# A change to a kernel

A Trainium2 kernel in raw Bass. Each change is traced through the code before it is run; then its result is given, and at the end why.

## The inputs

From the reference program:

~~~python
D_MODEL = 1024
BATCH = 1
SEQ = 512
DEPTH = 2
SSM_GROUP = 16
N_GROUPS = D_MODEL // SSM_GROUP
SSM_STATE = 64
N_HEADS = 16
HEAD_DIM = D_MODEL // N_HEADS
ATTN_DIM = N_HEADS * HEAD_DIM
D_FF = 4 * D_MODEL
Q_BLOCK = 128
N_A_LAYERS = DEPTH // 2
N_B_LAYERS = DEPTH - N_A_LAYERS
RMS_EPS = 1e-6
DT_MIN = 1e-3
DT_MAX = 1e-1
DEPTH_2 = 1
MEM_LEN = 256
DIFF_HEADS = 8
DIFF_HEAD_DIM = 64
DIFF_V_DIM = 2 * DIFF_HEAD_DIM
DIFF_QK_WIDTH = DIFF_HEADS * 2 * DIFF_HEAD_DIM
DIFF_WIDTH = DIFF_HEADS * DIFF_V_DIM
CONV_WIDTH = D_MODEL
CONV_K = 3
MEM_HEADS = 4
MEM_HEAD_DIM = 256
MEM_WIDTH = MEM_HEADS * MEM_HEAD_DIM
N_BRANCH = 3
D_FF_2 = 4 * D_MODEL
NORM_EPS = 1e-6
MASK_VALUE = -1e30
SPLIT_SIZES = (DIFF_QK_WIDTH, DIFF_QK_WIDTH, DIFF_WIDTH, 3 * CONV_WIDTH, MEM_WIDTH, N_BRANCH * D_MODEL)
SPLIT_POINTS = tuple(int(v) for v in np.cumsum(SPLIT_SIZES)[:-1])
PROJ_WIDTH = int(sum(SPLIT_SIZES))
_drawn_inputs = setup_inputs
def setup_inputs(seed=0):
    out = dict(first_inputs(seed))
    for name, value in second_inputs(seed + 1).items():
        if name != "x":
            out[name + "_2"] = value
    return out
def setup_inputs(seed=0):
    import zlib
    import numpy as np
    out = dict(_drawn_inputs(seed))
    spreads = {}
    factors = {'ssm_a_re': 64.0,
     'norm_mem_g_2': 8.0,
     'q_norm_g_2': 6.577,
     'k_norm_g_2': 6.163,
     'lam_k1_2': 2.997,
     'lam_q2_2': 24.141,
     'lam_k2_2': 64.0,
     'subln_g_2': 11.855,
     'mq_norm_g_2': 8.0,
     'mk_norm_g_2': 8.0,
     'norm_mlp_g_2': 3.802}
    for name, (base, spread) in spreads.items():
        noise = np.random.default_rng([zlib.crc32(name.encode()), seed]).standard_normal(out[name].shape)
        drawn = base * np.exp(spread * noise) if base else spread * noise
        out[name] = __import__('jax').numpy.asarray(drawn.astype(out[name].dtype))
    for name, factor in factors.items():
        out[name] = (out[name] * factor).astype(out[name].dtype)
    return out
~~~

## The kernel

This version passes the check below. Parts that the changes do not touch are left out, as marked.

~~~python
import math
from contextlib import ExitStack
import numpy as np
import concourse.bass as bass
from concourse import mybir
F32 = mybir.dt.float32
F32R = mybir.dt.float32r
ACT = mybir.ActivationFunctionType
ALU = mybir.AluOpType
AX = mybir.AxisListType
P = 128
D = 1024
L = 512
KC = D // P
TB = L // P
DFF = 4 * D
QUARTERS = DFF // D
EPS = 1e-6
G = 64
GC = 16
NS = 64
CH = P // GC
NK = L // CH
GB = 8
BATCHES = G // GB
# ... lines 26 to 30 left out
HD = 64
DH = 8
MH = 4
ML = 256
MB = ML // P
STAGES = [("glu", 16)]
for _m in ("mlp1", "mlp2", "mlp3"):
    if _m == "mlp2":
# ... lines 39 to 45 stand in the diff
for _n, _c in STAGES:
# ... lines 47 to 52 stand in the diff
PERS = [D, 256, 128]
# ... lines 54 to 56 left out
        self.at, self.idx, self.it, self.body = at, idx, it, body
    def done(self, d=0):
        n = self.at + d + 1
        return n if self.it is None else self.it * self.body + n
# ... lines 61 to 63 left out
    def chunk(self, per=1):
        n = self.idx // per
        return n if self.it is None else self.it * (self.body // per) + n
# ... lines 67 to 69 left out
    def up(self, sem, by=1):
        self.n[sem] = self.n.get(sem, 0) + by
        return self.now(sem)
    def now(self, sem, d=0):
        n = self.n.get(sem, 0) + d
        return n if self.it is None or not self.per.get(sem) else self.it * self.per[sem] + n
def loop(eng, cnt, times, per):
    before = {s: cnt.n.get(s, 0) for s in per}
# ... lines 78 to 84 left out
def slabs(eng, cnt, name, per, body=4, peel=0):
    first, count = FIRST[name], COUNT[name]
# ... lines 87 to 98 left out
def two_blocks(nc, a):
    ctx = ExitStack()
    base = 16512
    KB = 1024
    def at(name, off, shape, dt=F32):
        return nc.alloc_sbuf_tensor_at(name, [P] + list(shape), dt, offset=base + off)
    R = at("resid", 0, [KC, L])
    raw = at("w_raw", 16 * KB, [RAW, D])
    WH = at("w_hi", 32 * KB, [2, D], F32R)
    WL = at("w_lo", 40 * KB, [2, D], F32R)
    M = at("merged", 48 * KB, [KC, L])
    P1, P2, P3, P4 = (64 + 32 * i for i in range(4))
    XH, XL = at("x_hi", P1 * KB, [KC, L], F32R), at("x_lo", (P1 + 16) * KB, [KC, L], F32R)
    AH, AL = at("a_hi", P2 * KB, [KC, L], F32R), at("a_lo", (P2 + 16) * KB, [KC, L], F32R)
    QH, QL = at("q_hi", P3 * KB, [KC, L], F32R), at("q_lo", (P3 + 16) * KB, [KC, L], F32R)
    KH, KL = at("k_hi", P4 * KB, [KC, L], F32R), at("k_lo", (P4 + 16) * KB, [KC, L], F32R)
# ... lines 115 to 127 left out
    D_PL, D_PH = at("dif_pl", 53 * KB, [NE], F32R), at("dif_ph", 58 * KB, [NE], F32R)
# ... lines 129 to 139 stand in the diff
        so += nbytes
        assert so <= 192 * KB, so
        return at(name, so - nbytes, shape, dt)
    U = ss("ssm_u", G * NK * 4, [G, NK])
    V = ss("ssm_v", G * NK * 4, [G, NK])
    S = ss("ssm_s", G * NK * 4, [G, NK])
    soS = so - G * NK * 4
    Bre, Bim = (at(n, soS + i * G * GC * 4, [G, GC]) for i, n in enumerate(("b_re", "b_im")))
# ... lines 148 to 153 stand in the diff
    KP = ss("ssm_kp", 2 * GB * (2 * CH - 1) * GC * 4, [2, GB, 2 * CH - 1, GC])
# ... lines 155 to 166 left out
    so = 192 * KB
# ... lines 168 to 175 left out
    RB = sm("rms", [L])
    T, T2, SQ, ACC, PSQ = (sm(n, [L]) for n in ("t", "t2", "sq", "acc", "psq"))
    VAL = at("val", (P2 + 28) * KB, [L])
    ident = sm("ident", [P])
    onesd = sm("ones", [P])
    bo64 = sm("ones64", [P])
    bo16 = PSQ[:, 0:P]
    maskr, identr = sm("mask_r", [P], F32R), sm("ident_r", [P], F32R)
    VECT, COLT = sm("vecs", [len(VECS), KC]), sm("cols", [len(COLS)])
    vec = {n: VECT[:, i, :] for i, n in enumerate(VECS)}
    col = {n: COLT[:, i:i + 1] for i, n in enumerate(COLS)}
    lamv = at("lam_v", (P4 + 31) * KB, [4 * HD])
    mx, sums, rs = sm("mx", [2, TB]), sm("sums", [2, TB]), sm("rs", [2, TB])
    lam2, nlam, epsc = sm("lam2", [2]), sm("nlam", [1]), sm("epsc", [len(PERS) + 1])
    vec["final_mix"] = sm("final_mix", [KC])[:]
    MBUF = (T, VAL, at("val2", (P2 + 24) * KB, [L]), at("val3", (P2 + 30) * KB, [L]))
# ... lines 192 to 197 stand in the diff
        for i, n in enumerate(names.split()):
# ... lines 199 to 201 left out
    with ctx:
        LIN = [pb("lin0"), pb("lin1")]
        SCP = ctx.enter_context(nc.psum_tensor("sc", [P, 2 * 512], F32))
        SC = [SCP[:, 0:512], SCP[:, 512:1024], pb("sc2")]
        CS = [SC[0][:, 0:P], SC[2][:, 0:2 * P], SC[0][:, P:L], SC[1][:]]
        BANKS = ((3,), (2, 0), (1,))
        TRP = ctx.enter_context(nc.psum_tensor("tr", [P, 2 * 512], F32))
        TR = [TRP[:, 0:512], TRP[:, 512:1024], pb("tr2")]
        AUX = TR[2]
        MS = [SC[qb // 2][:, qb % 2 * ML:(qb % 2 + 1) * ML] for qb in range(TB)]
        MO = (SC[2], TR[2])
        XTP, YTP = (LIN[i][:].rearrange("p (j g) -> p j g", j=CH) for i in range(2))
        TW = SCP[:].rearrange("p (g j c) -> p g j c", g=GB, j=CH)
# ... lines 215 to 221 stand in the diff
        s_raw = [sem(f"raw_full{i}") for i in range(RAW)]
        s_hi, s_lo = sem("w_hi_done"), sem("w_lo_done")
        s_used, s_evac = sem("slab_used"), sem("slab_evac")
        s_x, s_hid = sem("x_ready"), sem("hid_ready")
        s_t, s_h = sem("t_ready"), sem("h_ready")
        s_step, s_astep, s_pstep = sem("dve_step"), sem("act_step"), sem("pool_step")
        s_in = [sem(f"in{i}") for i in range(7)]
        s_out = sem("out_written")
        s_ss, s_ms, s_v, s_rt = sem("sumsq_ready"), sem("meansq_ready"), sem("var_ready"), sem("root_ready")
        s_sig, s_sq, s_tp = sem("sig_ready"), sem("square_ready"), sem("transposed")
# ... lines 232 to 236 left out
        s_ph, s_pl, s_o, s_oh = sem("probs_hi"), sem("probs_lo"), sem("attn_out"), sem("attn_hi")
        s_tab, s_b0, s_cl, s_wt, s_wtt, s_wi = (sem(n) for n in ("tables_ready", "b0_ready", "cl_ready", "wt_ready", "wt_transposed", "wi_ready"))
        s_k, s_kp, s_vk, s_vr, s_yk = (sem(n) for n in ("kernels_done", "kp_ready", "inflow_done", "inflow_read", "within_done"))
        s_mt = [sem(f"mt_full{i}") for i in range(2)]
        s_u, s_usq, s_usum = (sem(n) for n in ("u_ready", "u_squares", "u_sum"))
        s_pow, s_xt, s_kd = (sem(n) for n in ("powers_ready", "power_tables", "kp_d_added"))
        s_mid, s_state, s_y2, s_z = (sem(n) for n in ("block_states_ready", "states_ready", "y2_done", "z_ready"))
# ... lines 244 to 249 stand in the diff
        block = ctx.enter_context(nc.Block())
# ... lines 251 to 258 left out
        def _(sp):
            def load(slot, slab, full):
# ... lines 261 to 275 stand in the diff
                             a["z"][h * D // ZP:(h + 1) * D // ZP].rearrange("(n p) t -> p n t", p=P)).then_inc(s_zb[h], 16)
            for h in range(ZP):
                sp.wait_ge(s_z, (h + 1) * BATCHES // ZP)
# ... lines 279 to 316 left out
        def _(pe):
# ... lines 318 to 337 left out
            def chunks(n=KC, per=1):
                x0 = c.now(s_x)
                c.up(s_x, n)
                return lambda k: x0 + per * (k + 1)
            def stage(name, xh, xl, cols=L, ready=None, norm=False, mid=None, mid_at=3):
                first = ready is not None
                second = None
                for sl in slabs(pe, c, name, {}, peel=int(first)):
                    if second is not None:
                        linear(sl, xh, xl, cols, second, None, 2)
                    else:
# ... lines 349 to 364 stand in the diff
                    last = nc.tensor.transpose(TRP[:, g * P:(g + 1) * P], WT[:, g, :, :].rearrange("p j c -> p (j c)"), ident[:])
# ... lines 366 to 381 stand in the diff
                if b:
# ... lines 383 to 386 left out
                                            CL[:, at_g, :, :].rearrange("p j c -> p (j c)"), start=True, stop=True)
# ... lines 388 to 393 stand in the diff
                last.then_inc(s_yk, 1)
            pe.wait_ge(s_b0, 2)
            def keep_clock(bank, n):
                for _ in range(n):
                    nc.tensor.matmul(bank[:], ident[:], U[:, 0:GB, :].rearrange("p g k -> p (g k)"), start=True, stop=True)
# ... lines 399 to 406 left out
                last.then_inc(s_y2, 1)
# ... lines 408 to 425 stand in the diff
            keep_clock(WB[7], 1)
# ... lines 427 to 641 left out
            def mixed(name, xh, xl):
                for sl in slabs(pe, c, name, {}, peel=1):
                    if sl.idx % 2 == 0:
                        linear(sl, XH, XL)
                    else:
                        if sl.idx == 1:
# ... lines 648 to 676 stand in the diff
                if h + 1 < MH:
# ... lines 678 to 690 left out
                for j in range(2):
                    cols = slice((2 * h + j) * P, (2 * h + j + 1) * P)
                    for kb in range(MB):
                        nc.tensor.matmul(MO[j][:], MVH[:, kb, cols], M_PH[:, kb, :], start=(kb == 0), stop=False)
# ... lines 695 to 702 stand in the diff
            c = Counts()
            def split_hi(sl):
                if sl.at + 2 >= NSLAB: return
                b, r = (sl.at + 2) % 2, (sl.at + 2) % RAW
                act.wait_ge(s_raw[r], sl.raw_full(2))
                if sl.at >= 0:
                    act.wait_ge(s_used, sl.done())
                nc.scalar.activation(WH[:, b, :], raw[:, r, :], ACT.Copy).then_inc(s_hi, 1)
            def f32(ap):
                return ap.bitcast(F32)
            def hi(dst, src, scale=1.0):
                nc.scalar.activation(dst, src, ACT.Copy, scale=scale).then_inc(s_h, 1)
# ... lines 715 to 719 left out
            def root_and_half_square(y, ms, t, per):
                root(y, ms, per)
                act.wait_ge(s_rt, c.now(s_rt))
# ... lines 723 to 734 stand in the diff
            nc.scalar.activation(SA["er"], SA["zr"], ACT.Exp).then_inc(s_astep, 1)
            act.wait_ge(s_v, c.up(s_v))
            nc.scalar.activation(SA["sin"], SA["th"], ACT.Sin).then_inc(s_astep, 1)
            nc.scalar.activation(SA["cos"], SA["ph"], ACT.Sin).then_inc(s_astep, 1)
# ... lines 739 to 745 stand in the diff
                j = slice(first, first + CH)
                nc.scalar.activation(x[top], LR[top, j, :], ACT.Copy).then_inc(s_xt, 1)
# ... lines 748 to 760 stand in the diff
                    act.wait_ge(s_vk, b - 1)
                for j in range(2):
# ... lines 763 to 773 stand in the diff
                if b >= 2:
                    act.wait_ge(s_mt[b % 2], 16 * CH * (b // 2))
                for j in range(2):
                    nc.scalar.activation(KP[0:GC, b % 2, 4 * j:4 * j + 4, CH - 1:, :].rearrange("p g j c -> p g (j c)"),
# ... lines 778 to 787 stand in the diff
                    nc.scalar.activation(Y[:, b * GB:(b + 1) * GB, :].rearrange("p g k -> p (g k)"), WB[b][:], ACT.Gelu_apprx_tanh).then_inc(s_z, 1)
                act.wait_ge(s_z, (h + 1) * BATCHES // ZP)
# ... lines 790 to 805 left out
            def row(t, n):
                return t[:, bass.ds(n, 1), :].rearrange("p a t -> p (a t)") if not isinstance(n, int) else t[:, n, :]
# ... lines 808 to 814 stand in the diff
                    n = sl.chunk(2)
                    act.wait_ge(s_used, sl.done())
# ... lines 817 to 841 left out
            def keys(name, dst, blocks=TB, behind=None):
                for sl in slabs(act, c, name, {s_tp: 4}, peel=int(behind is not None)):
                    split_hi(sl)
                    if behind is not None and sl.idx == 0:
                        behind()
                    act.wait_ge(s_tp, c.up(s_tp))
                    hi(dst[:, 0:blocks, bass.ds(sl.chunk() * P, P)], TR[0][:, 0:blocks * P].rearrange("p (b d) -> p b d", b=blocks))
# ... lines 849 to 978 left out
            def mixed(name, b):
                for sl in slabs(act, c, name, {s_mg: 2}):
                    split_hi(sl)
                    if sl.idx % 2 == 0:
                        act.wait_ge(s_evac, sl.done())
                        nc.scalar.activation(SQ[:], T[:], ACT.Sigmoid, bias=gain(b, sl.chunk(2))).then_inc(s_sig, 1)
                    else:
                        c.up(s_mg)
# ... lines 987 to 1007 stand in the diff
                for kb in range(MB):
                    nc.scalar.activation(M_PH[:, kb, :], TR[kb][:], ACT.Copy).then_inc(s_ph, 1)
                if h + 1 < MH:
                    mem_exps()
# ... lines 1012 to 1025 stand in the diff
        def _(dve):
            c = Counts()
            TT, STT, TS = nc.vector.tensor_tensor, nc.vector.scalar_tensor_tensor, nc.vector.tensor_scalar
            def after(ins):
                ins.then_inc(s_step, 1)
                dve.wait_ge(s_step, c.up(s_step))
            def f32(ap):
                return ap.bitcast(F32)
            def split_lo(sl):
                if sl.at + 2 >= NSLAB: return
                b, r = (sl.at + 2) % 2, (sl.at + 2) % RAW
                dve.wait_ge(s_hi, sl.done(2))
                TT(WL[:, b, :], raw[:, r, :], f32(WH[:, b, :]), ALU.subtract).then_inc(s_lo, 1)
            def lo(dst, src, h, ready, scale=1.0):
                dve.wait_ge(s_h, c.up(s_h))
                STT(out=dst, in0=src, scalar=scale, in1=f32(h), op0=ALU.mult, op1=ALU.subtract).then_inc(ready, 1)
                c.up(ready)
            def row(t, n):
                return t[:, bass.ds(n, 1), :].rearrange("p a t -> p (a t)") if not isinstance(n, int) else t[:, n, :]
            def gain(name, n):
                v = vec[name]
                return v[:, bass.ds(n, 1)] if not isinstance(n, int) else v[:, n:n + 1]
            def split_read():
                dve.wait_ge(s_x, c.now(s_x))
# ... lines 1050 to 1052 left out
            def refine(y, ms, t, eps):
                after(STT(out=t, in0=y, scalar=-0.5, in1=y, op0=ALU.mult, op1=ALU.mult))
                after(STT(out=t, in0=ms, scalar=eps, in1=t, op0=ALU.add, op1=ALU.mult))
                after(STT(out=y, in0=t, scalar=1.5, in1=y, op0=ALU.add, op1=ALU.mult))
# ... lines 1057 to 1092 left out
            after(TT(A_["s1"], A_["t0"], A_["t1"], ALU.add))
# ... lines 1094 to 1100 stand in the diff
                shape = [P, n, G]
# ... lines 1102 to 1236 left out
            def keys(name, rb, h, l, cols=L, blocks=TB, behind=None):
                for sl in slabs(dve, c, name, {s_h: 4, s_x: 4}, peel=int(behind is not None)):
                    dve.wait_ge(s_used, sl.done())
                    TT((T, T2)[sl.idx % 2][:, 0:cols], LIN[sl.at % 2][:, 0:cols], rb, ALU.mult).then_inc(s_evac, 1)
                    split_lo(sl)
                    if behind is not None and sl.idx == 0:
                        behind()
                    s = bass.ds(sl.chunk() * P, P)
                    lo(l[:, 0:blocks, s], TR[0][:, 0:cols].rearrange("p (b d) -> p b d", b=blocks), h[:, 0:blocks, s], s_x)
# ... lines 1246 to 1468 left out
            def mixed(name, first=False):
                per = {s_sig: 2, s_mg: 2}
                for sl in slabs(dve, c, name, per):
# ... lines 1472 to 1485 left out
                    TT(T2[:], LIN[sl.at % 2][:], SQ[:], ALU.mult).then_inc(s_evac, 1)
                    split_lo(sl)
                    dve.wait_ge(s_evac, sl.done())
# ... lines 1489 to 1500 stand in the diff
                        dve.wait_ge(s_sc, c.up(s_sc))
# ... lines 1502 to 1509 left out
            def mem_probs():
                dve.wait_ge(s_e, c.up(s_e, TB))
# ... lines 1512 to 1518 stand in the diff
                mem_gate(2 * h)
# ... lines 1520 to 1525 left out
# ... lines 1526 to 1532 stand in the diff
                dve.wait_ge(s_used, sl.done())
                dve.wait_ge(s_sig, c.up(s_sig))
                if n:
                    dve.wait_ge(s_mg, c.now(s_mg))
                TT(T2[:], LIN[sl.at % 2][:], MG[n][:], ALU.mult).then_inc(s_evac, 1)
                split_lo(sl)
                dve.wait_ge(s_evac, sl.done())
# ... lines 1540 to 1546 stand in the diff
        @block.gpsimd
        def _(pool):
            c = Counts()
            g_ = nc.gpsimd
            def after(ins):
                ins.then_inc(s_pstep, 1)
                pool.wait_ge(s_pstep, c.up(s_pstep))
# ... lines 1554 to 1575 left out
# ... lines 1576 to 1581 stand in the diff
                    return (t[:, :, b * GB:(b + 1) * GB].rearrange("p j g -> p g j").unsqueeze(3)
# ... lines 1583 to 1630 left out
def kernel(**inputs):
# ... lines 1632 to 1635 left out
    def cols(w):
        return w.reshape(KC, P, -1, P).transpose(2, 1, 0, 3).reshape(-1, P, D)
    def weave(*parts):
        return np.stack(parts, axis=1).reshape(-1, P, D)
    def mlp(w1, w2):
        up, down = cols(w1), [cols(w2[q * D:(q + 1) * D]) for q in range(QUARTERS)]
# ... lines 1642 to 1648 left out
    part = [win[i * KC:(i + 1) * KC] for i in range(10)]
    w = np.concatenate(
        [weave(glu[0:KC], glu[KC:])] + mlp(x["mlp_w1"][0], x["mlp_w2"][0])
# ... lines 1652 to 1658 stand in the diff
# ... lines 1659 to 1661 left out
    vecs = dict(mlp0=x["mlp_norm"][0], mix1=x["mix_norm"][1], kv=x["kv_norm"], mlp1=x["mlp_norm"][1],
                final=x["final_norm"], mix_2=x["norm_mix_g_2"][0], memg=x["norm_mem_g_2"][0],
                mlp_2=x["norm_mlp_g_2"][0], cw0=x["conv_w_2"][0, 0], cw1=x["conv_w_2"][0, 1], cw2=x["conv_w_2"][0, 2],
                bg0=bg[0:D], bg1=bg[D:2 * D], bg2=bg[2 * D:])
# ... lines 1666 to 1669 left out
    mq, mk = x["mq_norm_g_2"][0], x["mk_norm_g_2"][0]
# ... lines 1671 to 1681 left out
    ssm_s = np.concatenate([logdt, twice(x["ssm_a_re"][0]), twice(x["ssm_a_im"][0]), g0, skip], axis=1)
    xs = x["x"][0]
# ... lines 1684 to 1690 stand in the diff
        vecs=np.stack([feat(vecs[n]) for n in VECS], axis=1), cols=np.stack([colsd[n] for n in COLS], axis=1),
        lamv=np.broadcast_to(lamv[None, :], (P, 4 * HD)),
        mem=x["mem_2"][0].T.reshape(KC, P, ML).transpose(1, 0, 2))
# ... lines 1694 to 1699 stand in the diff
    return r.results[0]["out"].transpose(2, 1, 0).reshape(1, L, D)
~~~

## The check

Each version is built for the chip and then run in the instruction-level simulator with its race detector on. The run must end, and the outputs must be finite and agree with the reference within bounds. A version can fail by a data race, a semaphore race, a deadlock, NaN or inf, wrong values, a read of memory that it has not written, or a refusal by the build. The simulator fills memory that was never written with NaN and refuses most reads of bytes that still belong to an earlier tile.

## Change 1, to the kernel above

~~~diff
--- before.py
+++ after.py
@@ -39,7 +39,7 @@
         STAGES += [("fox_f", 1), ("fox_qkv", 24), ("fox_o", 8)]
     if _m == "mlp3":
         STAGES += [("dif_q", 8), ("dif_k", 8), ("dif_v", 8), ("conv", 24), ("dif_o", 16), ("conv_o", 16),
-                   ("mem_k", 8), ("mem_v", 8), ("mem_q", 8), ("mem_g", 8), ("mem_o", 8), ("merge_o", 8)]
+                   ("mem_q", 8), ("mem_g", 8), ("mem_o", 8), ("merge_o", 8)]
     STAGES += [(_m + ".up0", 8), (_m + ".up1", 8), (_m + ".down0", 8), (_m + ".up2", 8), (_m + ".down1", 8),
                (_m + ".up3", 8), (_m + ".down2", 8), (_m + ".down3", 8)]
 FIRST, COUNT, NSLAB = {}, dict(STAGES), 0
@@ -47,6 +47,7 @@
     FIRST[_n] = NSLAB
     NSLAB += _c
 RAW = 4
+MEM_SLABS, MEM_PAIRS, MEM_ROWS = 16, 8, 4
 VECS = ["mlp0", "mix1", "kv", "mlp1", "final", "mix_2", "memg", "mlp_2", "cw0", "cw1", "cw2", "bg0", "bg1", "bg2"]
 COLS = ["bf", "qg", "kg", "sub", "mq0", "mq1", "mk0", "mk1", "sgn"]
 E_OFF = [P * n * (n + 1) // 2 for n in range(TB)]
@@ -129,11 +130,11 @@
     CU, CY = at("conv_u", P4 * KB, [KC, L]), at("conv_y", (P4 + 16) * KB, [KC, L])
     XQ, XQG = at("x_sq", P2 * KB, [KC, L]), at("x_gain_sq", (P2 + 16) * KB, [KC, L])
     MX = at("mem_x", P2 * KB, [KC, ML])
-    MXH, MXL = at("mem_xh", (P2 + 8) * KB, [KC, ML], F32R), at("mem_xl", (P2 + 16) * KB, [KC, ML], F32R)
+    KR, VR = at("mem_k_raw", (P2 + 8) * KB, [KC, ML]), at("mem_v_raw", (P2 + 16) * KB, [MB, D])
     M_E = at("mem_e", (P2 + 8) * KB, [TB, ML])
     M_PH, M_PL = at("mem_ph", (P2 + 16) * KB, [MB, L], F32R), at("mem_pl", (P2 + 20) * KB, [MB, L], F32R)
-    MKH, MKL = at("mk_hi", P4 * KB, [KC, ML], F32R), at("mk_lo", (P4 + 8) * KB, [KC, ML], F32R)
-    MVH, MVL = at("mv_hi", (P4 + 16) * KB, [MB, D], F32R), at("mv_lo", (P4 + 24) * KB, [MB, D], F32R)
+    MKH, MKL = at("mk_hi", P3 * KB, [KC, ML], F32R), at("mk_lo", (P3 + 8) * KB, [KC, ML], F32R)
+    MVH, MVL = at("mv_hi", (P3 + 16) * KB, [MB, D], F32R), at("mv_lo", (P3 + 24) * KB, [MB, D], F32R)
     so = 48 * KB
     def ss(name, nbytes, shape, dt=F32):
         nonlocal so
@@ -148,6 +149,8 @@
     Cre, Cim, B0, DK = (at(n, i * G * GC * 4, [G, GC]) for i, n in enumerate(("c_re", "c_im", "b_0", "d_diag")))
     CL = ss("ssm_cl", G * CH * GC * 4, [G, CH, GC])
     Y = ss("ssm_y", G * NK * 4, [G, NK])
+    USQ = at("ssm_usq", so - 3 * G * NK * 4, [G, NK])
+    ME, MST = at("mem_early", so - 8 * KB, [KC, ML]), at("mem_stage", so - 16 * KB, [MEM_ROWS, 2 * ML])
     WT = at("ssm_wt", 32 * KB, [GB, CH, GC])
     WI = [at("ssm_wi0", 36 * KB, [GB, P]), at("ssm_wi1", 44 * KB, [GB, P])]
     MT = at("ssm_mt", 40 * KB, [2, GB, P])
@@ -192,6 +195,9 @@
     MG = [at(f"mem_gate{i}", (P2 + off) * KB, [L]) for i, off in enumerate((0, 2, 4, 6, 12, 14, 24, 30))]
     MRB = at("mem_rms", (P2 + 26) * KB, [ML])
     MSQ = at("mem_sq", (P2 + 27) * KB, [ML])
+    MT2, KACC = at("mem_t", P2 * KB, [ML]), at("mem_acc", (P2 + 1) * KB, [ML])
+    KSQ = at("mem_k_sq", (P2 + 2) * KB, [2 * ML])
+    KEYR, KEYT = at("key_rms", (P2 + 28) * KB, [MB]), at("key_t", (P2 + 28) * KB + 32, [MB])
     SA = {}
     for tile, names in ((T2, "logdt are aim gain skip dt er zr"), (SQ, "th ph sin cos n den"),
                         (ACC, "t0 t1 wr wi s1 s2 s3 num"), (T, "w_si_r w_si_i skip_g rms_a root")):
@@ -215,7 +221,9 @@
         for i, n in enumerate("fr fi var rms".split()):
             SA[n] = SC[2][:, i * G:(i + 1) * G]
         TBA = SCP[:].rearrange("p (g c) -> p g c", c=GC)
-        IN = (SC[2], TR[2])
+        IN = SC[2]
+        KEYM = TR[1][:, 0:MB * HD].rearrange("p (b c) -> p b c", b=MB)[:, :, 0]
+        MB_OF = [TR[0], TR[1], TR[0], TR[2], TR[2], SC[2], TR[2], SC[1]]
         WB = (LIN[0], LIN[1], TR[0], TR[1], SC[2], TR[2], SC[0], SC[1])
         def sem(name):
             return ctx.enter_context(nc.semaphore(name))
@@ -244,6 +252,12 @@
         s_zd, s_zb = ([sem(f"{n}{i}") for i in range(ZP)] for n in ("z_dram", "zb_full"))
         s_mg = sem("merged_ready")
         s_memin = sem("mem_in")
+        s_cols, s_me, s_mex = sem("cols_in"), sem("mem_early_in"), sem("mem_scaled")
+        s_mw = [sem(f"mem_w{i}") for i in range(RAW)]
+        s_mu, s_mread, s_mst, s_kvr = sem("mem_slab_used"), sem("mem_pair_read"), sem("mem_stored"), sem("mem_kv_raw_in")
+        s_keym, s_keyr, s_krt, s_kt, s_ksq, s_km, s_kroot, s_kn, s_khi, s_vhi, s_mkv = (sem(n) for n in (
+            "key_means", "key_root", "key_rms_ready", "mem_k_scaled", "mem_k_squared", "mem_k_means", "mem_k_root",
+            "mem_k_normed", "mem_k_hi", "mem_v_hi", "mem_kv_ready"))
         s_xq, s_xsum, s_xcomb = sem("x_squared"), sem("x_sums_ready"), sem("x_sums_combined")
         s_gfm, s_rnorm = sem("final_mix_ready"), sem("resid_normed")
         maskf = RB[:, 0:P]
@@ -261,15 +275,38 @@
                 sp.dma_start(raw[:, slot, :], a["w"][bass.ds(slab, 1), :, :].rearrange("a p n -> (a p) n")).then_inc(full, 16)
             sp.wait_ge(s_in[0], 16)
             sp.dma_start(U[:], a["x_a"]).then_inc(s_in[6], 16)
+            sp.dma_start(ME[:], a["mem"]).then_inc(s_me, 16)
             sp.wait_ge(s_in[5], 48)
-            for s in range(RAW):
+            def mem_load(i):
+                if i >= RAW:
+                    sp.wait_ge(s_mu, i - RAW + 1)
+                sp.dma_start(raw[:, i % RAW, :], a["w_mem"][i]).then_inc(s_mw[i % RAW], 16)
+            def mem_store(p):
+                sp.wait_ge(s_mread, p + 1)
+                sp.dma_start(a["kv"][p], MST[:, p % MEM_ROWS, :]).then_inc(s_mst, 16)
+            def weights(s):
+                sp.wait_ge(s_mu, MEM_SLABS - RAW + s + 1)
                 load(s, s, s_raw[s])
+            for i in range(RAW):
+                mem_load(i)
+            for p in range(MEM_PAIRS - 3):
+                for i in range(2):
+                    mem_load(RAW + 2 * p + i)
+                mem_store(p)
             for b in range(BATCHES):
+                if b == 4:
+                    for i in range(2):
+                        mem_load(MEM_SLABS - 2 + i)
+                    mem_store(MEM_PAIRS - 3)
                 sp.wait_ge(s_kd, b + 1)
                 if b >= 2:
                     sp.wait_ge(s_yk, b - 1)
                 for j in range(CH):
                     toeplitz_rows(sp, b, j)
+            for p in range(2):
+                mem_store(MEM_PAIRS - 2 + p)
+                for i in range(2):
+                    weights(2 * p + i)
             def z_load(h):
                 sp.wait_ge(s_zd[h], 16 * CH)
                 sp.dma_start(ZB[:, h * KC // ZP:(h + 1) * KC // ZP, :],
@@ -349,16 +386,44 @@
                         linear(sl, xh, xl, cols, mid if first else None, ready if first else None, mid_at)
                     second = mean_square if first and norm else None
                     first = False
+            mem_at = [0]
+            def memory(n):
+                for i in range(mem_at[0], mem_at[0] + n):
+                    slab, k = divmod(i, KC)
+                    pair, half = divmod(slab, 2)
+                    bank = MB_OF[pair]
+                    if k == 0:
+                        pe.wait_ge(s_mw[slab % RAW], 16 * (slab // RAW + 1))
+                        if half == 0 and bank in MB_OF[:pair]:
+                            pe.wait_ge(s_mread, pair)
+                    if slab < MEM_SLABS // 2:
+                        last = nc.tensor.matmul(bank[:, half * ML:(half + 1) * ML], raw[:, slab % RAW, k * P:(k + 1) * P], ME[:, k, :],
+                                                start=(k == 0), stop=(k == KC - 1))
+                    else:
+                        for j in range(2 * k, 2 * k + 2):
+                            mb, ch = divmod(j, KC)
+                            o = mb * ML + half * P
+                            last = nc.tensor.matmul(bank[:, o:o + P], ME[:, ch, mb * P:(mb + 1) * P], raw[:, slab % RAW, ch * P:(ch + 1) * P],
+                                                    start=(ch == 0), stop=(ch == KC - 1))
+                    if k == KC - 1:
+                        last.then_inc(s_mu, 1)
+                mem_at[0] += n
             pe.wait_ge(s_const, 1)
             for h in range(2):
                 pe.wait_ge(s_usq, h + 1)
                 for b in range(h * BATCHES // 2, (h + 1) * BATCHES // 2):
-                    last = nc.tensor.matmul(AUX[:], bo16, Y[:, b * GB:(b + 1) * GB, :].rearrange("p g k -> p (g k)"),
+                    last = nc.tensor.matmul(AUX[:], bo16, USQ[:, b * GB:(b + 1) * GB, :].rearrange("p g k -> p (g k)"),
                                             start=(b == 0), stop=(b == BATCHES - 1))
             last.then_inc(s_usum, 1)
+            pe.wait_ge(s_mex, KC)
+            memory(48)
+            pe.wait_ge(s_v, 3)
+            memory(16)
             pe.wait_ge(s_u, 1)
             def transposes(b):
                 pe.wait_ge(s_wt, b + 1)
+                if b == 0:
+                    pe.wait_ge(s_mread, 3)
                 if b:
                     pe.wait_ge(s_wi, 2 * b)
                 for g in range(GB):
@@ -366,16 +431,18 @@
                 last.then_inc(s_wtt, 1)
             def inflow(b):
                 pe.wait_ge(s_wi, 2 * (b + 1))
-                if b >= 2:
-                    pe.wait_ge(s_vr, b - 1)
+                if b:
+                    pe.wait_ge(s_vr, b)
                 for g in range(GB):
-                    last = nc.tensor.matmul(IN[b % 2][:, g * NK:(g + 1) * NK], WI[b % 2][:, g, :], U[:, b * GB + g, :],
+                    last = nc.tensor.matmul(IN[:, g * NK:(g + 1) * NK], WI[b % 2][:, g, :], U[:, b * GB + g, :],
                                             start=True, stop=True)
                 last.then_inc(s_vk, 1)
             transposes(0)
             for b in range(1, BATCHES):
                 transposes(b)
+                memory(2)
                 inflow(b - 1)
+            memory(2)
             inflow(BATCHES - 1)
             def kernels(b):
                 pe.wait_ge(s_cl, b + 1)
@@ -388,6 +455,8 @@
                 last.then_inc(s_k, 1)
             def within(b):
                 pe.wait_ge(s_mt[b % 2], 16 * CH * (b // 2 + 1))
+                if WB[b] in MB_OF:
+                    pe.wait_ge(s_mread, max(p for p in range(MEM_PAIRS) if MB_OF[p] is WB[b]) + 1)
                 for g in range(GB):
                     last = nc.tensor.matmul(WB[b][:, g * NK:(g + 1) * NK], MT[:, b % 2, g, :], U[:, b * GB + g, :],
                                             start=(g == 0), stop=False)
@@ -408,18 +477,19 @@
             kernels(0)
             kernels(1)
             pe.wait_ge(s_vr, BATCHES)
-            keep_clock(WB[5], 4)
-            for b in range(BATCHES - 2):
+            memory(8)
+            for b, n in enumerate((4, 4, 5, 5, 6, 0)):
                 kernels(b + 2)
-                if b:
-                    keep_clock(WB[5], 1)
+                memory(n)
                 within(b)
             pe.wait_ge(s_kp, 2 * BATCHES)
+            memory(6)
             pe.wait_ge(s_mid, 1)
-            keep_clock(WB[7], 5)
+            memory(10)
             for b in range(2):
                 outflow(b)
             within(6)
+            pe.wait_ge(s_mread, MEM_PAIRS)
             keep_clock(WB[7], 4)
             for b in range(2, 6):
                 outflow(b)
@@ -648,29 +718,43 @@
                             pe.wait_ge(s_x, c.now(s_x))
                         linear(sl, xh, xl)
             mixed("dif_o", QH, QL)
-            c.up(s_x, KC)
             mean_square(ML)
-            mixed("conv_o", KH, KL)
+            for mb in range(MB):
+                last = nc.tensor.matmul(TR[1][:, mb * HD:(mb + 1) * HD], ACC[:, mb * P:(mb + 1) * P], onesd[:, 0:HD],
+                                        start=(mb == 0), stop=(mb == MB - 1))
+            last.then_inc(s_keym, 1)
+            def key_means():
+                pe.wait_ge(s_ksq, c.up(s_ksq))
+                for j in range(2):
+                    last = nc.tensor.matmul(AUX[:, 0:ML], onesd[:], KSQ[:, j * ML:(j + 1) * ML], start=(j == 0), stop=(j == 1))
+                last.then_inc(s_km, 1)
+            def conv_out():
+                for sl in slabs(pe, c, "conv_o", {s_ksq: 1}):
+                    if sl.idx % 2 == 0:
+                        linear(sl, XH, XL, mid=key_means if sl.idx % 4 == 2 else None)
+                    else:
+                        if sl.idx == 1:
+                            pe.wait_ge(s_x, c.now(s_x))
+                        linear(sl, KH, KL)
+            conv_out()
             def mem_scores(h):
                 for qb in range(TB):
                     q = slice(qb * P, (qb + 1) * P)
                     for j in range(2):
                         ch = 2 * h + j
-                        nc.tensor.matmul(MS[qb], QH[:, ch, q], MKH[:, ch, :], start=(j == 0), stop=False)
-                        nc.tensor.matmul(MS[qb], QH[:, ch, q], MKL[:, ch, :], start=False, stop=False)
-                        last = nc.tensor.matmul(MS[qb], QL[:, ch, q], MKH[:, ch, :], start=False, stop=(j == 1))
+                        nc.tensor.matmul(MS[qb], KH[:, ch, q], MKH[:, ch, :], start=(j == 0), stop=False)
+                        nc.tensor.matmul(MS[qb], KH[:, ch, q], MKL[:, ch, :], start=False, stop=False)
+                        last = nc.tensor.matmul(MS[qb], KL[:, ch, q], MKH[:, ch, :], start=False, stop=(j == 1))
                     if qb % 2:
                         last.then_inc(s_sc, 1)
             def mem_gate(i, mid=None):
                 linear(Slab(FIRST["mem_g"] + i, i, None, 0), XH, XL, mid=mid)
-            tail = head_norm("mem_k", onesd, MXH, MXL, ML, 2)
-            c.up(s_x, KC)
-            tail = to_keys("mem_v", MXH, MXL, ML, MB, first=tail)
             mem_x0 = c.now(s_x)
             def first_mem_scores():
                 pe.wait_ge(s_x, mem_x0 + 2)
+                pe.wait_ge(s_mkv, 4 * MH)
                 mem_scores(0)
-            tail = head_norm("mem_q", onesd, XH, XL, L, 2, first=tail, before_last=first_mem_scores)
+            tail = head_norm("mem_q", onesd, XH, XL, L, 2, before_last=first_mem_scores)
             for h in range(MH):
                 mem_gate(2 * h, tail if h == 0 else None)
                 pe.wait_ge(s_e, c.up(s_e, TB))
@@ -695,8 +779,8 @@
                         nc.tensor.matmul(MO[j][:], MVH[:, kb, cols], M_PL[:, kb, :], start=False, stop=False)
                         last = nc.tensor.matmul(MO[j][:], MVL[:, kb, cols], M_PH[:, kb, :], start=False, stop=(kb == MB - 1))
                     last.then_inc(s_o, 1)
-            stage("mem_o", QH, QL, ready=chunks())
-            stage("merge_o", KH, KL, ready=chunks())
+            stage("mem_o", KH, KL, ready=chunks())
+            stage("merge_o", QH, QL, ready=chunks())
             mlp("mlp3")
         @block.scalar
         def _(act):
@@ -723,12 +807,12 @@
                 nc.scalar.activation(t, y, ACT.Square, scale=0.5 ** 0.5).then_inc(s_rt, 1)
                 c.up(s_rt)
             act.dma_start(T2[:, 0:5 * G], a["ssm_s"]).then_inc(s_in[0], 16)
+            act.dma_start(COLT[:], a["cols"]).then_inc(s_cols, 16)
             for dst, name in ((Bre, "b_re"), (Bim, "b_im"), (GR, "gain_r")):
                 act.dma_start(dst[:], a[name]).then_inc(s_in[5], 16)
+            act.dma_start(VECT[:], a["vecs"]).then_inc(s_in[2], 16)
             for dst, name in ((Cre, "c_re"), (Cim, "c_im")):
                 act.dma_start(dst[:], a[name]).then_inc(s_in[4], 16)
-            act.dma_start(VECT[:], a["vecs"]).then_inc(s_in[2], 16)
-            act.dma_start(COLT[:], a["cols"]).then_inc(s_in[2], 16)
             act.wait_ge(s_in[0], 16)
             nc.scalar.activation(SA["dt"], SA["logdt"], ACT.Exp).then_inc(s_astep, 1)
             act.wait_ge(s_v, c.up(s_v))
@@ -739,7 +823,16 @@
             act.wait_ge(s_in[6], 16)
             for h in range(2):
                 g = slice(h * G // 2, (h + 1) * G // 2)
-                nc.scalar.activation(Y[:, g, :], U[:, g, :], ACT.Square).then_inc(s_usq, 1)
+                nc.scalar.activation(USQ[:, g, :], U[:, g, :], ACT.Square).then_inc(s_usq, 1)
+            act.wait_ge(s_in[2], 16)
+            act.wait_ge(s_me, 16)
+            for k in range(KC):
+                nc.scalar.activation(ME[:, k, :], ME[:, k, :], ACT.Copy, scale=vec["memg"][:, k:k + 1]).then_inc(s_mex, 1)
+            def mem_read(p):
+                act.wait_ge(s_mu, 2 * (p + 1))
+                if p >= MEM_ROWS:
+                    act.wait_ge(s_mst, 16 * (p - MEM_ROWS + 1))
+                nc.scalar.activation(MST[:, p % MEM_ROWS, :], MB_OF[p][:], ACT.Copy).then_inc(s_mread, 1)
             top, bot = slice(0, NS), slice(NS, P)
             act.wait_ge(s_pow, 1)
             for first, x, y in ((0, XT, YT), (1, XTP, YTP)):
@@ -748,13 +841,17 @@
                 nc.scalar.activation(x[bot], LI[bot, j, :], ACT.Copy).then_inc(s_xt, 1)
                 nc.scalar.activation(y[top], LI[top, j, :], ACT.Copy, scale=-1.0).then_inc(s_xt, 1)
                 nc.scalar.activation(y[bot], LR[bot, j, :], ACT.Copy).then_inc(s_xt, 1)
+            mem_read(0)
             root(SA["rms_a"], SA["var"], D, s_v)
             act.wait_ge(s_rt, c.now(s_rt))
             nc.scalar.activation(SA["rms"], SA["rms_a"], ACT.Copy).then_inc(s_rt, 1)
             c.up(s_rt)
+            mem_read(1)
             act.wait_ge(s_tab, 1)
             for half, src in ((slice(0, NS), BBr), (slice(NS, P), BBi)):
                 nc.scalar.activation(B0[half], src[half], ACT.Copy).then_inc(s_b0, 1)
+            mem_read(2)
+            mem_read(3)
             def inflow_weights(b):
                 act.wait_ge(s_wtt, b + 1)
                 if b >= 2:
@@ -763,11 +860,12 @@
                     nc.scalar.activation(WI[b % 2][:, 4 * j:4 * j + 4, :].rearrange("p g n -> p (g n)"), TR[j][:], ACT.Copy).then_inc(s_wi, 1)
             def inflow_read(b):
                 act.wait_ge(s_vk, b + 1)
-                nc.scalar.activation(V[:, b * GB:(b + 1) * GB, :].rearrange("p g k -> p (g k)"), IN[b % 2][:], ACT.Copy).then_inc(s_vr, 1)
+                nc.scalar.activation(V[:, b * GB:(b + 1) * GB, :].rearrange("p g k -> p (g k)"), IN[:], ACT.Copy).then_inc(s_vr, 1)
             inflow_weights(0)
             for b in range(1, BATCHES):
                 inflow_weights(b)
                 inflow_read(b - 1)
+            mem_read(4)
             inflow_read(BATCHES - 1)
             def kernels(b):
                 act.wait_ge(s_k, b + 1)
@@ -778,10 +876,14 @@
                                          SC[j][0:GC, :].rearrange("p (g n) -> p g n", g=4), ACT.Copy).then_inc(s_kp, 1)
             for b in range(BATCHES):
                 kernels(b)
+                if b in (3, 6):
+                    mem_read(5 + b // 6)
             act.wait_ge(s_kd, BATCHES)
             for i in range(2):
                 act.wait_ge(s_mt[i], 16 * CH * BATCHES // 2)
             act.dma_start(R[:], a["x_b"]).then_inc(s_in[1], 16)
+            mem_read(MEM_PAIRS - 1)
+            act.wait_ge(s_mst, 16 * MEM_PAIRS)
             def gelus(h):
                 for b in range(h * BATCHES // ZP, (h + 1) * BATCHES // ZP):
                     act.wait_ge(s_y2, b + 1)
@@ -808,7 +910,6 @@
             def gain(name, n):
                 v = vec[name]
                 return v[:, bass.ds(n, 1)] if not isinstance(n, int) else v[:, n:n + 1]
-            act.wait_ge(s_in[2], 32)
             for sl in slabs(act, c, "glu", {s_t: 2}, peel=1):
                 split_hi(sl)
                 if sl.idx % 2:
@@ -987,21 +1088,44 @@
             act.wait_ge(s_evac, FIRST["conv"] + COUNT["conv"])
             act.wait_ge(s_o, c.now(s_o))
             act.dma_start(MX[:], a["mem"]).then_inc(s_memin, 16)
+            for h in range(MH):
+                act.dma_start(KR[:, 2 * h:2 * h + 2, :].rearrange("p j m -> p (j m)"), a["kv"][h]).then_inc(s_kvr, 16)
+                act.dma_start(VR[:, :, 2 * h * P:2 * (h + 1) * P], a["kv"][MH + h].rearrange("p (b d) -> p b d", b=MB)).then_inc(s_kvr, 16)
             mixed("dif_o", "bg0")
-            act.wait_ge(s_memin, 16)
-            for n in range(KC):
-                hi(MXH[:, n, :], MX[:, n, :], vec["memg"][:, n:n + 1])
             root(MRB[:], AUX[:, 0:ML])
-            mixed("conv_o", "bg1")
-            head_norm("mem_k", MKH, MBUF, ML, 2, 2 * P)
-            keys("mem_v", MVH, MB)
+            act.wait_ge(s_keym, 1)
+            nc.scalar.activation(KEYR[:], KEYM, ACT.Abs_reciprocal_sqrt, bias=epsc[:, 0:1]).then_inc(s_keyr, 1)
+            def heads(t, n):
+                return t[:, bass.ds(n * 2, 2), :].rearrange("p j m -> p (j m)") if not isinstance(n, int) else t[:, 2 * n:2 * n + 2, :].rearrange("p j m -> p (j m)")
+            def conv_out():
+                act.wait_ge(s_krt, 1)
+                for sl in slabs(act, c, "conv_o", {s_kt: 1, s_km: 1, s_kn: 1}):
+                    split_hi(sl)
+                    h = sl.chunk(4)
+                    if sl.idx % 2 == 0:
+                        act.wait_ge(s_evac, sl.done())
+                        nc.scalar.activation(SQ[:], T[:], ACT.Sigmoid, bias=gain("bg1", sl.chunk(2))).then_inc(s_sig, 1)
+                    if sl.idx % 4 == 0:
+                        act.wait_ge(s_kt, c.up(s_kt))
+                        nc.scalar.activation(KSQ[:], heads(KR, h), ACT.Square).then_inc(s_ksq, 1)
+                    if sl.idx % 4 == 1:
+                        for mb in range(MB):
+                            v = bass.ds(h * 2 * P, 2 * P) if not isinstance(h, int) else slice(2 * h * P, 2 * (h + 1) * P)
+                            nc.scalar.activation(MVH[:, mb, v], VR[:, mb, v], ACT.Copy, scale=KEYR[:, mb:mb + 1]).then_inc(s_vhi, 1)
+                    if sl.idx % 4 == 2:
+                        act.wait_ge(s_km, c.up(s_km))
+                        nc.scalar.activation(KACC[:], AUX[:, 0:ML], ACT.Abs_reciprocal_sqrt, bias=epsc[:, 1:2]).then_inc(s_kroot, 1)
+                    if sl.idx % 4 == 3:
+                        act.wait_ge(s_kn, c.up(s_kn))
+                        nc.scalar.activation(heads(MKH, h), heads(KR, h), ACT.Copy).then_inc(s_khi, 1)
+            conv_out()
             def mem_exps():
                 for qb in range(TB):
                     if qb % 2 == 0:
                         act.wait_ge(s_mx, c.up(s_mx))
                     nc.scalar.activation(M_E[:, qb, :], MS[qb], ACT.Exp,
                                          bias=mx[:, 0, qb:qb + 1], accum_out=sums[:, 0, qb:qb + 1]).then_inc(s_e, 1)
-            head_norm("mem_q", QH, MBUF, L, 2, 2 * P, mem_exps)
+            head_norm("mem_q", KH, MBUF, L, 2, 2 * P, mem_exps)
             for h in range(MH):
                 split_hi(Slab(FIRST["mem_g"] + 2 * h, 2 * h, None, 0))
                 act.wait_ge(s_tp, c.up(s_tp))
@@ -1012,14 +1136,14 @@
                 split_hi(Slab(FIRST["mem_g"] + 2 * h + 1, 2 * h + 1, None, 0))
                 for j in range(2):
                     act.wait_ge(s_o, c.up(s_o))
-                    nc.scalar.activation(QH[:, 2 * h + j, :], MO[j][:], ACT.Copy).then_inc(s_oh, 1)
+                    nc.scalar.activation(KH[:, 2 * h + j, :], MO[j][:], ACT.Copy).then_inc(s_oh, 1)
             act.wait_ge(s_evac, FIRST["mem_g"] + COUNT["mem_g"])
             for n in range(KC):
                 nc.scalar.activation(MG[n][:], MG[n][:], ACT.Sigmoid, bias=gain("bg2", n)).then_inc(s_sig, 1)
             for n in range(KC):
                 split_hi(Slab(FIRST["mem_o"] + n, n, None, 0))
                 act.wait_ge(s_mg, c.up(s_mg))
-                hi(KH[:, n, :], M[:, n, :])
+                hi(QH[:, n, :], M[:, n, :])
             residual_hi("merge_o", "mlp_2")
             mlp("mlp3", ())
         @block.vector
@@ -1094,7 +1218,7 @@
             after(TT(A_["t0"], LI[:, 1, :], A_["are"], ALU.mult))
             after(TT(A_["t1"], A_["num"], A_["aim"], ALU.mult))
             after(TT(A_["s2"], A_["t0"], A_["t1"], ALU.subtract))
-            dve.wait_ge(s_in[2], 32)
+            dve.wait_ge(s_cols, 16)
             after(STT(out=A_["fr"], in0=A_["s1"], scalar=col["sgn"], in1=A_["den"], op0=ALU.mult, op1=ALU.mult))
             after(STT(out=A_["fi"], in0=A_["s2"], scalar=col["sgn"], in1=A_["den"], op0=ALU.mult, op1=ALU.mult))
             for n in (1, 2, 4):
@@ -1489,12 +1613,49 @@
                     TT(row(M, n), row(M, n), T2[:], ALU.add).then_inc(s_mg, 1)
                     c.up(s_mg)
             mixed("dif_o", first=True)
-            for n in range(KC):
-                lo(MXL[:, n, :], MX[:, n, :], MXH[:, n, :], s_x, gain("memg", n))
             inv_rms(MRB[:], AUX[:, 0:ML], ML)
-            mixed("conv_o")
-            head_norm("mem_k", MRB[:], ["mk0", "mk1"], MKH, MKL, MBUF, ML, 2, 2 * P)
-            keys("mem_v", MRB[:], MVH, MVL, ML, MB)
+            dve.wait_ge(s_keyr, 1)
+            refine(KEYR[:], KEYM, KEYT[:], EPS)
+            dve.sem_inc(s_krt, 1)
+            dve.wait_ge(s_kvr, 16 * 2 * MH)
+            def heads(t, n):
+                return t[:, bass.ds(n * 2, 2), :] if not isinstance(n, int) else t[:, 2 * n:2 * n + 2, :]
+            def conv_out():
+                for sl in slabs(dve, c, "conv_o", {s_sig: 2, s_mg: 2, s_kroot: 1, s_khi: 1, s_vhi: 2, s_step: 3}):
+                    dve.wait_ge(s_used, sl.done())
+                    h, n = sl.chunk(4), sl.chunk(2)
+                    if sl.idx % 2 == 0:
+                        split_read()
+                        TT(T[:], LIN[sl.at % 2][:], RB[:], ALU.mult).then_inc(s_evac, 1)
+                    else:
+                        dve.wait_ge(s_sig, c.up(s_sig))
+                        TT(T2[:], LIN[sl.at % 2][:], SQ[:], ALU.mult).then_inc(s_evac, 1)
+                    split_lo(sl)
+                    if sl.idx % 2:
+                        dve.wait_ge(s_evac, sl.done())
+                        TT(row(M, n), row(M, n), T2[:], ALU.add).then_inc(s_mg, 1)
+                        c.up(s_mg)
+                    if sl.idx % 4 == 0:
+                        TT(heads(KR, h), heads(KR, h), MRB[:].unsqueeze(1).to_broadcast([P, 2, ML]), ALU.mult).then_inc(s_kt, 1)
+                    if sl.idx % 4 == 1:
+                        for mb in range(MB):
+                            v = bass.ds(h * 2 * P, 2 * P) if not isinstance(h, int) else slice(2 * h * P, 2 * (h + 1) * P)
+                            dve.wait_ge(s_vhi, c.up(s_vhi))
+                            STT(out=MVL[:, mb, v], in0=VR[:, mb, v], scalar=KEYR[:, mb:mb + 1], in1=f32(MVH[:, mb, v]),
+                                op0=ALU.mult, op1=ALU.subtract).then_inc(s_mkv, 1)
+                    if sl.idx % 4 == 2:
+                        dve.wait_ge(s_kroot, c.up(s_kroot))
+                        after(STT(out=MT2[:], in0=KACC[:], scalar=0.5, in1=KACC[:], op0=ALU.mult, op1=ALU.mult))
+                        after(STT(out=MT2[:], in0=AUX[:, 0:ML], scalar=EPS * 2 * P / D, in1=MT2[:], op0=ALU.add, op1=ALU.mult))
+                        after(STT(out=KACC[:], in0=MT2[:], scalar=-1.5, in1=KACC[:], op0=ALU.add, op1=ALU.mult))
+                        for j in range(2):
+                            k = KR[:, bass.ds(h * 2 + j, 1), :].rearrange("p a m -> p (a m)") if not isinstance(h, int) else KR[:, 2 * h + j, :]
+                            i = STT(out=k, in0=k, scalar=col[f"mk{j}"], in1=KACC[:], op0=ALU.mult, op1=ALU.mult)
+                        i.then_inc(s_kn, 1)
+                    if sl.idx % 4 == 3:
+                        dve.wait_ge(s_khi, c.up(s_khi))
+                        TT(heads(MKL, h), heads(KR, h), f32(heads(MKH, h)), ALU.subtract).then_inc(s_mkv, 2)
+            conv_out()
             def mem_max():
                 for qb in range(TB):
                     if qb % 2 == 0:
@@ -1512,7 +1673,7 @@
                 after(nc.vector.reciprocal(rs[:, 0, :], sums[:, 0, :]))
                 for qb in range(TB):
                     TS(M_E[:, qb, :], M_E[:, qb, :], rs[:, 0, qb:qb + 1], None, ALU.mult).then_inc(s_p, 1)
-            head_norm("mem_q", RB[:], ["mq0", "mq1"], QH, QL, MBUF, L, 2, 2 * P, mem_max, mem_probs)
+            head_norm("mem_q", RB[:], ["mq0", "mq1"], KH, KL, MBUF, L, 2, 2 * P, mem_max, mem_probs)
             for h in range(MH):
                 if h:
                     mem_probs()
@@ -1526,7 +1687,7 @@
                 mem_gate(2 * h + 1)
                 for j in range(2):
                     dve.wait_ge(s_oh, c.up(s_oh))
-                    TT(QL[:, 2 * h + j, :], MO[j][:], f32(QH[:, 2 * h + j, :]), ALU.subtract).then_inc(s_x, 1)
+                    TT(KL[:, 2 * h + j, :], MO[j][:], f32(KH[:, 2 * h + j, :]), ALU.subtract).then_inc(s_x, 1)
                     c.up(s_x)
             for n in range(KC):
                 sl = Slab(FIRST["mem_o"] + n, n, None, 0)
@@ -1540,7 +1701,7 @@
                 TT(M[:, n, :], M[:, n, :], T2[:], ALU.add).then_inc(s_mg, 1)
                 c.up(s_mg)
                 norm_resid(n)
-                lo(KL[:, n, :], M[:, n, :], KH[:, n, :], s_x)
+                lo(QL[:, n, :], M[:, n, :], QH[:, n, :], s_x)
             dve.wait_ge(s_rnorm, KC)
             residual("merge_o", "mlp_2")
             mlp("mlp3", ())
@@ -1576,6 +1737,7 @@
             pool.sem_inc(s_const, 1)
             after(g_.memset(KP[0:GC, :, :, :, :], 0.0))
             pool.wait_ge(s_in[4], 32)
+            pool.wait_ge(s_usum, 1)
             pool.wait_ge(s_xt, 4)
             for b in range(BATCHES):
                 def tab(t):
@@ -1652,7 +1814,7 @@
         + [cols(forget), weave(cols(x["attn_wq"][0]), cols(kvf[:, 0:D]), cols(kvf[:, D:2 * D])), cols(x["attn_wo"][0])]
         + mlp(x["mlp_w1"][1], x["mlp_w2"][1])
         + [part[0], part[1], part[2], weave(part[3], part[5], part[4]), weave(part[7], cols(x["w_attn_o_2"][0])),
-           weave(part[8], cols(x["w_conv_o_2"][0])), cols(x["w_mem_kv_2"][0]), part[6],
+           weave(part[8], cols(x["w_conv_o_2"][0])), part[6],
            part[9], cols(x["w_mem_o_2"][0]), cols(x["w_o_2"][0])]
         + mlp(x["w_mlp_in_2"][0], x["w_mlp_out_2"][0]))
     assert w.shape[0] == NSLAB
@@ -1684,7 +1846,7 @@
     x_a = xs.reshape(SB, SI, CH, G, GC)[:, :, ::-1].transpose(2, 4, 3, 1, 0).reshape(P, G, NK)
     lamv = np.concatenate([x[n][0] for n in ("lam_q1_2", "lam_k1_2", "lam_q2_2", "lam_k2_2")])
     arrays = dict(
-        w=w, x_a=x_a, x_b=xs.T.reshape(KC, P, L).transpose(1, 0, 2), ssm_s=ssm_s,
+        w=w, w_mem=cols(x["w_mem_kv_2"][0]), x_a=x_a, x_b=xs.T.reshape(KC, P, L).transpose(1, 0, 2), ssm_s=ssm_s,
         gain_r=np.broadcast_to(x["mix_norm"][0].reshape(1, G, GC), (P, G, GC)),
         b_re=twice(x["ssm_b_re"][0]), b_im=twice(x["ssm_b_im"][0]),
         c_re=twice(x["ssm_c_re"][0].transpose(0, 2, 1)), c_im=twice(x["ssm_c_im"][0].transpose(0, 2, 1)),
@@ -1694,6 +1856,7 @@
     arrays = {n: np.ascontiguousarray(v) for n, v in arrays.items()}
     aps = {n: nc.dram_tensor(n, v.shape, F32, kind="ExternalInput").ap() for n, v in arrays.items()}
     aps["z"] = nc.dram_tensor("z_scratch", (D, L), F32, kind="Internal").ap()
+    aps["kv"] = nc.dram_tensor("kv_scratch", (MEM_PAIRS, P, 2 * ML), F32, kind="Internal").ap()
     aps["out"] = nc.dram_tensor("out", (P, KC, L), F32, kind="ExternalOutput").ap()
     two_blocks(nc, aps)
     r = run_bass_kernel_spmd(nc, [arrays], core_ids=[0])
~~~

### Trace

1. Hunks in order.
- STAGES loses mem_k and mem_v. MEM_SLABS 16, MEM_PAIRS 8 and MEM_ROWS 4 are added.
- KR/VR replace MXH/MXL in P2. MK/MV tiles go from P4 to P3. USQ, ME and MST are laid over CL and Y. MT2, KACC, KSQ, KEYR and KEYT go into P2.
- IN becomes SC[2] alone. KEYM is in TR[1]. MB_OF lists a bank per pair. New semaphores: s_cols, s_me, s_mex, s_mw[4], s_mu, s_mread, s_mst, s_kvr and the key set.
- SP: loads of w_mem into `raw`, stores of MST to `kv`, delayed weight loads.
- PE: `memory(n)`, new waits, `conv_out`, KH/QH exchanged.
- ACT: s_cols, USQ, ME scaling, mem_read(0..7), `kv` loads, `conv_out`.
- DVE: s_cols, `refine(KEYR…)`, `conv_out`, KH/QH exchanged. Pool: wait on s_usum. Host: w_mem and kv.

2. Addresses. G*NK*4 = 16 KiB, CL is 32 KiB, Y 16 KiB. USQ at so−48 KiB is the first half of CL. MST (4×512×4 = 8 KiB) and ME (8 KiB) fill Y. Does Pool overwrite USQ early? `pool.wait_ge(s_usum, 1)` closes that for the Pool writes after it. Do gelus overwrite ME or MST early? Before them ACT runs mem_read(7), which needs s_mu 16, then `act.wait_ge(s_mst, 16 * MEM_PAIRS)`, the full total of 128. Both are closed.

3. Memory work on PE. Units: 48+16, then 8×2 = 16, then 8+24+6+10 = 48; total 128 = 16 slabs × 8. s_mu reaches 6, 8, 10, 11, 12 (b=1), 14 (b=4), 16. Slab 4 needs s_mread 2, since TR[0] was pair 0; mem_read(1) follows the root and does not need slab 4. Pair 3 uses AUX after `pe.wait_ge(s_v, 3)`. Pair 4 needs s_mread 4, given before inflow_weights(0).

4. Is there a cycle? SP p=4 loads slabs 12 and 13 at s_mu 9 and 10, then store(4) needs mem_read(4), which needs s_mu 10, reached before inflow(7). Toeplitz 0 to 3 follow. At PE b=2, slab 12 needs s_mread 6. mem_read(5) follows ACT kernels(3), which needs toeplitz 1 and s_mu 12, both reached at PE b=1. SP b=4 loads slabs 14 and 15 at s_mu 11 and 12 and stores pair 5. within(5) on TR[2] needs s_mread 7. mem_read(6) follows ACT kernels(6), which needs toeplitz 4, gated by s_yk 3; PE has issued kernels(6) and finished slab 13 at b=4. mem_read(7) needs s_mu 16, and PE waits for s_mread 8 only after all its units. No cycle appears.

5. The `raw` ring. `s_mw[i % RAW]` is one semaphore per slot. load(i) waits for s_mu i−3, after PE has waited for that slot's earlier load. Only one load per semaphore is in flight. weights(0..3) wait for s_mu 13..16, the last users of slots 0..3. Sound.

6. The MST ring. Row p%4 is written by `nc.scalar.activation(MST[:, p % MEM_ROWS, :], …).then_inc(s_mread, 1)` and read by `sp.dma_start(a["kv"][p], MST[:, p % MEM_ROWS, :]).then_inc(s_mst, 16)`. The reuse guard is `act.wait_ge(s_mst, 16 * (p - MEM_ROWS + 1))`, so p=4 waits for 16, p=5 for 32, p=6 for 48, p=7 for 64. Do 16 counts mean that store 0 has finished reading row 0? SP issues store 0 after s_mread 1, store 1 after s_mread 2, and so on. Between them SP waits only on s_mu and s_mread, never on s_mst. mem_read 1, 2 and 3 need no s_mst either. So before mem_read(4), several of stores 0 to 3 can be in flight at once, all adding to s_mst.

7. Could queue order rescue it? The Trainium skill's DMA page says a DMA's 16 is made of separate increments from engines that finish independently, that two DMAs in flight on one semaphore let `≥ 16·(k+1)` pass before DMA k is done, and that one semaphore per in-flight slot is needed. With four stores, 15 counts from store 0 plus one from store 1 pass the wait, and ACT rewrites row 0 while store 0 may still read it. No other printed edge ties mem_read(4) to store 0: SP's next steps do not wait for it, and PE never waits on s_mst. The p=5 to 7 waits have the same form. This is a wait that different increments can meet.

8. Early vectors. `act.wait_ge(s_in[2], 16)` now counts VECT alone, and COLT has its own s_cols, waited by DVE before col["sgn"]. Each is a full count of one DMA.

9. Late stage. ACT loads KR/VR after s_mst 128, so `kv` is written. DVE waits for `s_kvr, 16 * 2 * MH` = 128, the total of eight loads, so sharing there is harmless. What dwelt at P2+8..24 before is in left-out lines; the printed s_evac and s_o waits precede the loads.

10. conv_o, trip h. DVE scales KR (s_kt), ACT squares (s_ksq), PE key_means into AUX (s_km), ACT root (s_kroot), DVE three steps, then s_kn, ACT MKH (s_khi), DVE MKL. Per body of four: s_kt, s_km, s_kn, s_ksq, s_kroot, s_khi 1 each, s_vhi 2, s_step 3; they match the dictionaries. s_mkv gets 2+2 per head = 16 = 4·MH. MVH at P3+16 overwrites QL only after idx 0 has waited for s_evac, so dif_o has been consumed.

11. Sign. `scalar=-1.5` leaves KACC negative. ACT's root_and_half_square gives +y²/2 for the query norm, which suggests the same sign there; the DVE head_norm body is left out, so no fault rests on it. V's layout mb*ML+half*P agrees with the VR rearrange, and start at each ch==0 comes after the previous group in that bank has ended.

12. Weighing. The slot, bank and count checks close except s_mst, where intermediate waits share one counter among several outstanding stores. The forecast is that the race detector reports the wait in mem_read(4) as one that mixed increments can satisfy. The remaining doubt is whether the detector treats one queue's stores as completing in order, in which case the version would likely pass.

Verdict before the run: it fails with a semaphore race (chance of passing: 32 in 100).

### Result

The version failed with a data race.

~~~text
RaceCondition: Single-core race (core 0)
WRITE(merged_53) without proper synchronization with prior op READ(merged_53) which is Activation instruction #1063, but this WRITE is only synchronized with Activation instructions through #1062.
Prior Instruction I-12435 : ACT Activation wait:S[merged_ready]>=9 out=[dt.float32r@q_hi_58_set:[[4096, 128], [1, 512]]] in=[dt.float32@merged_53_set:[[4096, 128], [1, 512]], 0, 1, 0] func=ActivationFunctionType.Copy  update:S[h_ready]++1
Current Instruction I-17165 : DVE TensorTensor wait:S[slab_evac]>=274 out=[dt.float32@merged_53_set:[[4096, 128], [1, 512]]] in=[dt.float32@merged_53_set:[[4096, 128], [1, 512]], dt.float32@t2_131_set:[[512, 128], [1, 512]]] op=AluOpType.add  update:S[merged_ready]++1
~~~

## Trying a fix

The prior READ is ACT's `hi(QH[:, n, :], M[:, n, :])` at n=0, with `merged_ready>=9`. The current WRITE is DVE's `TT(M[:, n, :], M[:, n, :], T2[:], ALU.add)` in the mem_o loop. FIRST["mem_o"] is 273, so its `slab_evac>=274` also names n=0. Both mixed stages raise s_mg 8 times, so the first mem_o addition brings 17. The removed ACT `mixed("conv_o", "bg1")` counted its 8 through `c.up(s_mg)` and `s_mg: 2`. The new ACT `conv_out` counts none, so ACT waits for 8+1=9, already met during conv_o, and reads M[:, 0] before that addition. A repair can restore two counts per body of four, eight in all. Placed in `conv_out`, they match DVE's own two per trip and correct all eight mem_o waits at once.

~~~diff
--- before.py
+++ after.py
@@ -1100,5 +1100,5 @@
             def conv_out():
                 act.wait_ge(s_krt, 1)
-                for sl in slabs(act, c, "conv_o", {s_kt: 1, s_km: 1, s_kn: 1}):
+                for sl in slabs(act, c, "conv_o", {s_mg: 2, s_kt: 1, s_km: 1, s_kn: 1}):
                     split_hi(sl)
                     h = sl.chunk(4)
@@ -1106,4 +1106,6 @@
                         act.wait_ge(s_evac, sl.done())
                         nc.scalar.activation(SQ[:], T[:], ACT.Sigmoid, bias=gain("bg1", sl.chunk(2))).then_inc(s_sig, 1)
+                    else:
+                        c.up(s_mg)
                     if sl.idx % 4 == 0:
                         act.wait_ge(s_kt, c.up(s_kt))
~~~

ACT's mem_o waits become 17 to 24, each met by the DVE addition to the chunk that ACT then reads. DVE reaches those additions without needing the new reads, since its gates come from earlier sigmoids, so no cycle arises. No instruction or space is added. The shared s_mst waits stay as they were; the run passed their place without a report. What remains is a fault after mem_o, or wrong values, that this race hid. Chance of passing: 86 in 100.

The patched version passed the check.

The run confirms that ACT's missing s_mg counts were the fault; no chip ran it. The patch cures it with no order beyond what is needed: each ACT read waits for its own addition. One forecast reason, "without needing the new reads", is false: from chunk 1 on, DVE's addition follows `lo(QL[:, n, :], …)` of the chunk before, which waits through s_h for ACT's read. No cycle follows.

## Why change 1 failed

With increments of 1, as on `s_mg`, a wait on the producer's counter orders a read after a write only if its target is at least the producer's running total at that write. Here the target was 9 and the total at the first mem_o addition was 17. That is the code's own counting; before the change, ACT's `mixed("conv_o", "bg1")` kept it in step. The Trainium skill's overview page says engines synchronise only through semaphores, so a chip can read stale or half-updated data too. `lo` subtracts whatever QH holds, so the numeric damage may be only lost precision; not run.

The trace in hindsight. Step 10 went wrong by omission. It checked the new semaphores against the new dictionaries, without asking what the removed ACT `mixed` had counted. The kept ACT `mixed` prints `{s_mg: 2}`; DVE's new dictionary has `s_mg: 2`, ACT's has none. No step visited ACT's later `act.wait_ge(s_mg, c.up(s_mg))` in mem_o.

Step 12's "The slot, bank and count checks close except s_mst" is therefore false; its verdict of failure was right, but the place and the kind of race were not. The patched version passes with the s_mst lines unchanged, so this checker does not object to them.

Step 7's "No other printed edge ties mem_read(4) to store 0" is false too. mem_read(4) waits for s_mu 10, so for the full count of slab 9's load, which SP issues after store 0. Within one ring a later packet's write comes after an earlier packet's read, and both transfers cover 128 partitions, so a chip hazard is not shown. The waits of mem_read(5) to mem_read(7) have the same backing from slabs 11, 13 and 15. Step 11's negative KACC also stands in the patched version.

To carry over. When a shared loop helper is replaced by a hand-written copy on several engines, compare every counter update of the old body on each engine with the new one, then compute the next later wait on each such semaphore against the producer's running total.
